# A change to a kernel

A Trainium2 kernel in raw Bass. Each change is traced through the code before it is run; then its result is given, and at the end why.

## The inputs

From the reference program:

~~~python
D_MODEL = 1024
BATCH = 1
SEQ = 512
DEPTH = 2
CHUNK = 64
N_META = 16
HEAD_DIM = 64
N_Q_HEADS = D_MODEL // HEAD_DIM
N_KV_HEADS = N_Q_HEADS // 4
GROUP = N_Q_HEADS // N_KV_HEADS
WINDOW = 128
WINDOW_CHUNKS = WINDOW // CHUNK
CONV_CH = D_MODEL
CONV_K = 31
D_FF = ((8 * D_MODEL // 3 + 127) // 128) * 128
Q_W = N_Q_HEADS * HEAD_DIM
KV_W = N_KV_HEADS * HEAD_DIM
P_IN = 2 * CONV_CH + Q_W + 2 * KV_W + 2 * D_MODEL
EPS = 1e-6
NEG = -1e30
kernel_name = "hybrid_conformer_swa_sink_meta"
_drawn_inputs = setup_inputs
def setup_inputs(seed: int = 0) -> dict:
    key = jax.random.key(seed)
    ks = jax.random.split(key, 24)
    nrm = lambda k, shape, s: jax.random.normal(k, shape, jnp.float32) * s
    gain = lambda k, shape: 1.0 + nrm(k, shape, 0.05)
    return {
        "x": nrm(ks[0], (BATCH, SEQ, D_MODEL), 1.0),
        "meta_tokens": nrm(ks[1], (N_META, D_MODEL), 1.0),
        "ffn1_norm": gain(ks[2], (DEPTH, D_MODEL)),
        "ffn1_w_in": nrm(ks[3], (DEPTH, D_MODEL, 2 * D_FF), D_MODEL ** -0.5),
        "ffn1_w_out": nrm(ks[4], (DEPTH, D_FF, D_MODEL), D_FF ** -0.5),
        "mix_norm": gain(ks[5], (DEPTH, D_MODEL)),
        "w_in": nrm(ks[6], (DEPTH, D_MODEL, P_IN), D_MODEL ** -0.5),
        "gate_bias": nrm(ks[7], (DEPTH, 2 * D_MODEL), 0.02),
        "conv_w": nrm(ks[8], (DEPTH, CONV_K, CONV_CH), CONV_K ** -0.5),
        "conv_b": nrm(ks[9], (DEPTH, CONV_CH), 0.02),
        "conv_ln_g": gain(ks[10], (DEPTH, CONV_CH)),
        "conv_ln_b": nrm(ks[11], (DEPTH, CONV_CH), 0.02),
        "conv_w_out": nrm(ks[12], (DEPTH, CONV_CH, D_MODEL), CONV_CH ** -0.5),
        "q_norm": gain(ks[13], (DEPTH, HEAD_DIM)),
        "k_norm": gain(ks[14], (DEPTH, HEAD_DIM)),
        "attn_sinks": nrm(ks[15], (DEPTH, N_Q_HEADS), 0.5),
        "attn_w_out": nrm(ks[16], (DEPTH, Q_W, D_MODEL), Q_W ** -0.5),
        "w_out": nrm(ks[17], (DEPTH, D_MODEL, D_MODEL), D_MODEL ** -0.5),
        "ffn2_norm": gain(ks[18], (DEPTH, D_MODEL)),
        "ffn2_w_in": nrm(ks[19], (DEPTH, D_MODEL, 2 * D_FF), D_MODEL ** -0.5),
        "ffn2_w_out": nrm(ks[20], (DEPTH, D_FF, D_MODEL), D_FF ** -0.5),
    }
def setup_inputs(seed=0):
    import zlib
    import numpy as np
    out = dict(_drawn_inputs(seed))
    spreads = {}
    factors = {'gate_bias': 8.0,
     'conv_b': 3.191,
     'conv_ln_b': 6.589,
     'q_norm': 8.0,
     'k_norm': 8.0,
     'attn_sinks': 8.0}
    for name, (base, spread) in spreads.items():
        noise = np.random.default_rng([zlib.crc32(name.encode()), seed]).standard_normal(out[name].shape)
        drawn = base * np.exp(spread * noise) if base else spread * noise
        out[name] = __import__('jax').numpy.asarray(drawn.astype(out[name].dtype))
    for name, factor in factors.items():
        out[name] = (out[name] * factor).astype(out[name].dtype)
    return out
~~~

## The kernel

This version passes the check below. Parts that the changes do not touch are left out, as marked.

~~~python
from contextlib import ExitStack
import concourse.bass as bass
from concourse import mybir
F32, F32R = mybir.dt.float32, mybir.dt.float32r
ACT = mybir.ActivationFunctionType
ALU = mybir.AluOpType
AX = mybir.AxisListType
P = 128
DEPTH, D, SEQ, META = 2, 1024, 512, 16
CHUNK, HD, CONV_K = 64, 64, 31
FF = 2816
NT = META + SEQ
NH = NT // 2
LAST = DEPTH - 1
KD, KF = D // P, FF // P
CHUNKS = ((0, 11), (11, KF))
# ... lines 17 to 20 left out
KP = KD // 2
# ... lines 22 to 44 left out
GB_N = 11
TAPS = (9, 8, 7, 6, 7, 8, 3, 7, 4, 5, 8)
LATE = 9
U_SLOTS = 4
LN_SUMS = 2 * KD - 1
B_MIX = 0
B_ATT = B_MIX + GROUPS * GB_N
B_CONV, B_MO = B_ATT + KD, B_ATT + 2 * KD
NBLK = B_MO + KD
T_MIX, T_ATT, T_CONV, T_MO = B_MIX, B_ATT, B_CONV, B_MO
MIX_UNITS = (6, 4, 0, 2)
# ... lines 56 to 62 stand in the diff
NPOS = 1 + NCH
SB = 3
NBAT = NPOS // SB
WK = WIN + META
NS = 2 * SB * WK
PW = max(NS, 3 * NT // 2)
MB = 2 * META
MR = SB * MB
def tap_order():
    order, active, left = [], [0], {j: 0 for j in range(KD)}
    nxt = 1
# ... lines 74 to 83 left out
ORDER = tap_order()
# ... lines 85 to 113 left out
def tensor_order():
    for s in range(STAGES):
        for c, (a, b) in enumerate(CHUNKS):
            for j in range(s * KF + a, s * KF + b):
                yield "P1", j
                if j == s * KF:
                    yield "P5", j
                    yield "P2", j
                else:
                    yield "P2", j
                    if j > s * KF + a:
                        yield "P7", j - 1
                    yield "P5", j
# ... lines 127 to 138 left out
def freed(j, part):
    s, c, i = chunk_of(j)
    product = {"A": "P2", "S12": "P6", "S43": "P7", "A22": "P4"}[part]
# ... lines 142 to 155 left out
def out_freed(s, c, m):
    if m > 2:
        return USED["out", s, c, m - 3]
    return USED[("P6", "P7", "P2")[m], s * KF + CHUNKS[c][1] - 2]
def mix_freed(l, n):
# ... lines 161 to 164 left out
    if REGION[(2 * l + 1) * KF - 1] == 0:
        return USED[("P7", "P2", "P6")[n - 1], (2 * l + 1) * KF - 1]
# ... lines 167 to 178 left out
def build(nc, x, params, qk_gain, sinks, pairs, outs6, outs5, mixes, out):
    rows = lambda w: w.rearrange("l (k p) n -> p l k n", p=P)
    ctx = ExitStack()
    with ctx:
        def sb(name, shape, dt=F32, at=ctx):
            return at.enter_context(nc.sbuf_tensor(name, shape, dt))
# ... lines 185 to 188 left out
        x7h, x7l = sb("x7h", [P, KP, 7 * NH], F32R, shared), sb("x7l", [P, KP, 7 * NH], F32R, shared)
        tmp = sb("tmp", [P, 8 * NH], at=shared)
# ... lines 191 to 193 left out
        wha = sb("wha", [P, BASE_UNITS, KP, P], F32R)
        whole = ExitStack()
        wfa = sb("wfa", [P, BASE_UNITS, KP, P], at=whole)
        whole.close()
        wla = sb("wla", [P, BASE_UNITS, KP, P], F32R)
        pw = sb("pw", [P, 2, PW])
        rms = sb("rms", [P, NT])
        t0, t1 = sb("t0", [P, NT]), sb("t1", [P, NT])
# ... lines 202 to 217 left out
        whb = sb("whb", [P, MORE_UNITS, KP, P], F32R, ffn)
        whole = ExitStack()
        wfb = sb("wfb", [P, MORE_UNITS, KP, P], at=whole)
        whole.close()
        wlb = sb("wlb", [P, MORE_UNITS, KP, P], F32R, ffn)
        raw = sb("raw", [P, 2, 4 * KP, P], at=ffn)
# ... lines 224 to 278 left out
        def of_pair(j):
            post = j // KF == STAGES - 1
            return first(post), half(post)
        def x_bank(j):
            _, c, i = chunk_of(j)
            n = CHUNKS[c][1] - CHUNKS[c][0]
            return (ptr, po[:, 2, :], po[:, 3, :])[(n - 1 - i) % 3][:, 0:of_pair(j)[1]]
        def y_bank(j):
            return pov[:, 0:of_pair(j)[1]]
        def z_bank(j):
            return po[:, 0, 0:of_pair(j)[1]]
        def scratch(j):
            w = of_pair(j)[1]
            return tmp[:, 0:2 * w], tmp[:, 2 * w:4 * w], tmp[:, 4 * w:6 * w], tmp[:, 6 * w:7 * w], tmp[:, 7 * w:8 * w]
        def x7_scratch(s, kp):
            if s == 0 and kp % 2:
                return ga[:, 0:KP, :].rearrange("p k n -> p (k n)")
            return tmp[:, :]
        def first_sq(m):
            return ga[:, KP + m % 4, :]
# ... lines 299 to 319 left out
        prm_in, first_lo, sq_used = sem("prm_in"), sem("first_lo"), sem("sq_used")
# ... lines 321 to 324 left out
        b_done, t_step, x7_hi, x7_lo = sem("b_done"), sem("t_step"), sem("x7_hi"), sem("x7_lo")
        e1_done, e5_done, e6_done = sem("e1_done"), sem("e5_done"), sem("e6_done")
        c11_taken, c12_taken = sem("c11_taken"), sem("c12_taken")
# ... lines 328 to 338 left out
        stat_ready, std_ready, rms_ready = sem("stat_ready"), sem("std_ready"), sem("rms_ready")
# ... lines 340 to 363 left out
        def norm(l, which):
            return l * 3 + which
# ... lines 366 to 372 left out
            return tok0(max(b * SB, lead(l)))
        def short(l, g, i):
            return l == LAST and (i < 2 or i > 2 and FILL[g][i - 3][0] in (GA, GB))
        @block.sync
        def _(sp):
            def load_x(k):
                sp.dma_start(resid[:, k, :], x[:, k, :]).then_inc(x_in[k], 16)
            def load_pair(j):
                j0, j1 = run_of(j)
                if j - 2 >= j0:
# ... lines 383 to 392 stand in the diff
                sp.wait_ge(blk_used, out_freed(s, c, m))
                src = (outs6, outs5)[m % 2][(count - 1) // 2, :, :, :]
                sp.dma_start(units(f32_units, u, 2)[:, 0:k, :], src).then_inc(ob_in[m % 3], 16)
            def stage(s):
                for c, (ta, tb) in enumerate(CHUNKS):
                    for t in range(ta, tb):
                        j = s * KF + t
                        if j + 2 < run_of(j)[1]:
                            load_pair(j + 2)
                        if t == tb - 2:
# ... lines 403 to 414 left out
            for l in range(DEPTH):
                stage(2 * l)
                for g in range(GROUPS):
                    sp.wait_ge(kn_ready, l * GROUPS + g + 1)
                    sp.dma_start(kw[HD:P, :], kw[0:HD, :]).then_inc(kn_dup, 16)
                sp.wait_ge(blk_used, USED["mix", l, B_CONV])
# ... lines 421 to 423 left out
            for m in range(KD):
                sp.wait_ge(res_done, (STAGES * len(CHUNKS) - 1) * KD + m + 1)
                sp.dma_start(out[:, m, :], resid[:, m, META:]).then_inc(fin_out, 16)
            sp.wait_ge(fin_out, 16 * KD)
        @block.gpsimd
        def _(pool):
# ... lines 430 to 436 left out
            def base_lo(j):
                pool.wait_ge(a_neg, j - 1)
                pool.dma_start(units(lo_units, U_A[REGION[j]], 2), pairs[j, :, KP:3 * KP, :], accum_op=ALU.add)\
                    .then_inc(a_lo[j % 2], 16)
            def base22_lo(j):
                pool.wait_ge(a22_neg, j)
                pool.dma_start(units(lo_units, U_A22[REGION[j]], 1), pairs[j, :, 0:KP, :], accum_op=ALU.add)\
# ... lines 444 to 451 left out
            def stage(s):
                for c, (ta, tb) in enumerate(CHUNKS):
                    j0, j1 = s * KF + ta, s * KF + tb
                    more = j1 < run_of(j0)[1]
                    for j in range(j0, j1):
# ... lines 457 to 479 left out
        def _(act):
# ... lines 481 to 484 left out
            def neg(l, n):
# ... lines 486 to 489 left out
                func(mix_units(lo_units, n), mix_units(hi_units, n).bitcast(F32), ACT.Copy, scale=-1.0)\
                    .then_inc(w_neg, 1)
            def base_hi(j):
                act.wait_ge(raw_in[j % 2], 16 * (j // 2 + 1))
                if freed(j, "A"):
                    act.wait_ge(blk_used, freed(j, "A"))
                hi = units(hi_units, U_A[REGION[j]], 2)
                func(hi, raw[:, j % 2, KP:3 * KP, :], ACT.Copy).then_inc(a_hi, 1)
                if j < 2:
                    return
                act.wait_ge(a_hi, j + 1)
                func(units(lo_units, U_A[REGION[j]], 2), hi.bitcast(F32), ACT.Copy, scale=-1.0).then_inc(a_neg, 1)
            def base22_hi(j):
# ... lines 503 to 506 left out
                func(hi, raw[:, j % 2, 0:KP, :], ACT.Copy).then_inc(a22_hi, 1)
# ... lines 508 to 510 left out
                func(units(lo_units, U_A22[REGION[j]], 1), hi.bitcast(F32), ACT.Copy, scale=-1.0)\
                    .then_inc(a22_neg, 1)
            def sum_hi(j, part):
                act.wait_ge(s_sum, 4 * j + 2 * part + 2)
                u = (U_S12, U_S43)[part][REGION[j]]
                func(units(hi_units, u, 2), units(f32_units, u, 2), ACT.Copy).then_inc(s_hi, 1)
            def out_hi(s, c, m):
# ... lines 518 to 521 left out
                func(units(hi_units, u, 2)[:, 0:k, :], units(f32_units, u, 2)[:, 0:k, :], ACT.Copy).then_inc(ob_hi, 1)
            def copy_e1(j):
                act.wait_ge(blk_used, USED["P1", j])
                act.wait_ge(c12_taken, j)
                if j % KF == 0:
                    act.wait_ge(t_step, 4 * KP * (j // KF + 1) - 2)
                func(scratch(j)[4], x_bank(j), ACT.Copy).then_inc(e1_done, 1)
            def copy_e5(j):
                act.wait_ge(blk_used, USED["P5", j])
                act.wait_ge(c22_taken, j)
                func(scratch(j)[3], z_bank(j), ACT.Copy).then_inc(e5_done, 1)
            def copy_e6(j):
                act.wait_ge(blk_used, USED["P6", j])
                act.wait_ge(c11_taken, j + 1)
                func(scratch(j)[4], x_bank(j), ACT.Copy).then_inc(e6_done, 1)
# ... lines 537 to 540 left out
            def inner_hi(j):
                act.wait_ge(h_done, j + 1)
                a, w = of_pair(j)
                func(hh[:, chunk_of(j)[2], a:a + 2 * w], scratch(j)[2], ACT.Copy, scale=-1.0).then_inc(h_hi, 1)
            def x7_parts(l, which, s, m, gain):
                n = norm(l, which)
                a, w = of_pair(s * KF)
                kp, odd = divmod(m, 2)
                k = s * KP + kp
                tmp = x7_scratch(s, kp)
                if s:
                    act.wait_ge(acc_done, (n - 1) * (KD + 2) + m + 1)
                if m > (1 if s else 3):
                    act.wait_ge(x7_lo, X7_PARTS * (k - (s == 0)) - 1)
                func(tmp[:, 3 * w:5 * w] if odd else tmp[:, 6 * w:8 * w], resid[:, m, a:], ACT.Identity,
# ... lines 556 to 571 stand in the diff
                func(xh[:, m, :], xm, ACT.Identity, scale=gain).then_inc(x_hi, 1)
                func(sq_m[:, s, :], xm, ACT.Square).then_inc(x_sq, 1)
            def gain_of(row, m):
                if row is None:
                    return gnext[:, bass.ds(m, 1)]
                return lp[:, bass.ds(m, 1), row:row + 1].rearrange("p a b -> p (a b)")
            def std(l, which):
                act.wait_ge(*((stat_ready, norm(l, which)) if norm(l, which) else (sq_used, KD)))
                post = drops(l, which)
                func(cols(t0[:, :], post), bank(pstat, post), ACT.Sqrt, bias=eps1[:, :], scale=1.0 / D)\
                    .then_inc(std_ready, 1)
# ... lines 583 to 589 left out
                else:
                    x7_parts(lw, ww, 2 * lw + (ww == 2), m, gain)
            def ffn(l, f):
                s = 2 * l + f
                last_chunk = len(CHUNKS) - 1
                for c, (ta, tb) in enumerate(CHUNKS):
                    j0, j1 = s * KF + ta, s * KF + tb
                    more = j1 < run_of(j0)[1]
                    for j in range(j0, j1):
                        if j == j0:
                            copy_e1(j)
# ... lines 601 to 631 stand in the diff
                            out_hi(s, c, 0)
                            if more:
                                base_hi(j1)
                        copy_e5(j)
                        if j + 1 < j1:
                            sum_hi(j + 1, 1)
                        else:
                            out_hi(s, c, 1)
                        copy_e6(j)
                        if j + 1 < j1:
                            base22_hi(j + 1)
                        inner_hi(j - 1)
                    out_hi(s, c, 2)
                    silu(j1 - 1)
                    inner_hi(j1 - 1)
                    if more:
                        sum_hi(j1, 0)
                        base22_hi(j1)
                        sum_hi(j1, 1)
                    for m in range(KD):
# ... lines 652 to 654 left out
                        if m == KD - 1 and more:
                            base_hi(j1 + 1)
# ... lines 657 to 664 left out
            func(negm[:, 0, 0:1], eps1[:, :], ACT.Copy).then_inc(pt_ready, 1)
            act.wait_ge(prm_in, 16)
            for m in range(KD):
                act.wait_ge(x_in[m], 16)
                x7_parts(0, 0, 0, m, prm[:, m, R_FFN1 * DEPTH:R_FFN1 * DEPTH + 1])
                if m == 1:
                    base_hi(0)
                if m == 3:
                    base22_hi(0)
                if m == 5:
                    sum_hi(0, 0)
            sum_hi(0, 1)
            base_hi(1)
# ... lines 678 to 689 left out
            def take_windows(l, g, b):
                act.wait_ge(tr_ready, 2 * batch(l, g, b) + 1)
                act.wait_ge(pv_done, batch(l, g, b) + 1)
                func(pt[:, 1:, :, :], ptr[:, :].rearrange("p (i h n) -> p i h n", i=2, h=2), ACT.Copy)\
                    .then_inc(pt_ready, 1)
            def take_metas(l, g, b):
                act.wait_ge(tr_ready, 2 * batch(l, g, b) + 2)
                if b:
                    func(pt[:, 0, :, :], ptr[:, 0:2 * P].rearrange("p (h n) -> p h n", h=2), ACT.Copy)
                n = MR - metas_from(l, b) * MB
                func(ptm[0:n, :], ptr[0:n, 2 * P:3 * P], ACT.Copy).then_inc(pt_ready, 1)
# ... lines 701 to 703 left out
            def take_o(l, g, b):
                act.wait_ge(pv_done, batch(l, g, b) + 2)
                dst, src = o_view(ah[:, 2 * g:2 * g + 2, :], l, b)
                func(dst, src, ACT.Copy).then_inc(o_hi, 1)
            def head_std(l, g):
                act.wait_ge(qk_stat, l * GROUPS + g + 1)
                func(two(t0[0:HD, :]), pstat[0:HD, :, 0:NH], ACT.Sqrt, bias=eps1[0:HD, :],
                     scale=1.0 / HD).then_inc(kstd_ready, 1)
                func(vw[:, :, :], ptr[:, :].rearrange("p (c d) -> p c d", d=HD), ACT.Copy)
                for i in range(SB):
                    a = i * MB
                    func(vz[a:a + META, i, 0, :], pov[a:a + META, 64:64 + HD], ACT.Copy)
                    ins = func(vz[a:a + MB, i, 1, :], pov[a:a + MB, 128:128 + HD], ACT.Copy)
# ... lines 717 to 736 left out
            for l in range(DEPTH):
                ffn(l, 0)
                for g in range(GROUPS):
# ... lines 740 to 757 left out
                    func(t0[0:HD, :], kvp[0:HD, PAD:], ACT.Square).then_inc(ksq_ready, 1)
# ... lines 759 to 807 left out
                func(cols(t0[:, :], post), bank(pstat, post), ACT.Sqrt, bias=eps1[:, :], scale=1.0 / D)\
                    .then_inc(ln_std, 1)
                block_hi(B_ATT + 6)
                for k in range(KD):
# ... lines 812 to 815 left out
                    func(xh[:, k, a:], cv[:, k, a:], ACT.Copy).then_inc(ln_hi, 1)
# ... lines 817 to 819 left out
                for m in range(KD):
                    block_hi(B_CONV + 2 + m)
                    act.wait_ge(mg_sum, l * KD + m + 1)
                    func(mh[:, m, a:], t1[:, a:], ACT.Copy).then_inc(mg_hi, 1)
                j0 = (2 * l + 1) * KF
                for m in range(KD):
                    neg(l, B_MO + 3 + m)
                    if m == 1:
                        base_hi(j0)
                    if m == 2:
                        sum_hi(j0, 0)
                    if m == 3:
                        sum_hi(j0, 1)
                    if m == 5:
                        base22_hi(j0)
                    if m == 7:
                        base_hi(j0 + 1)
# ... lines 837 to 840 left out
        def _(pe):
            mm, tr = nc.tensor.matmul, nc.tensor.transpose
            def products(l, n, out_slot, kt, mh_, ml_, begin=True, last=True, before=None, mid=None,
# ... lines 844 to 847 left out
                for k in range(k0, kt):
                    if before:
                        before(k)
                    if mid and k == (kt - 2 if before else kt // 2):
# ... lines 852 to 860 left out
            def seventh(name, j, bank, begin=True, ks=range(KP), before=None):
                part, at, operand = PRODUCT[name]
                u, w = part[REGION[j]] + at, of_pair(j)[1]
                hi, lo = units(hi_units, u, 1), units(lo_units, u, 1)
                cols7 = slice(operand * w, (operand + 1) * w)
                for kp in ks:
                    if before:
                        before(kp)
                    for p, (a, b) in enumerate(((hi, x7h), (hi, x7l), (lo, x7h))):
                        ins = mm(bank, a[:, kp, :], b[:, kp, cols7], start=begin and kp == 0 and p == 0,
                                 stop=kp == KP - 1 and p == 2, skip_group_check=True)
                if KP - 1 in ks:
                    ins.then_inc(blk_used, 1)
            def free(l, t):
                pe.wait_ge(out_taken, tile(l, t) + 1)
            def stat(l, which):
                acc = acc_m
                pe.wait_ge(acc_done, norm(l, which) * (KD + 2))
# ... lines 879 to 881 left out
            def first_stat(m):
                pe.wait_ge(x_sq, m + 1)
                for h, t, width in pieces(False):
                    ins = mm(pstat[:, h, 0:width], ones[:, :], first_sq(m)[:, t:t + width], start=m == 0,
                             stop=m == KD - 1, skip_group_check=True)
                ins.then_inc(sq_used, 1)
            def x_tile(l, which):
                return lambda k: pe.wait_ge(x_lo, l * KD + k + 1)
            def late_products(j):
# ... lines 891 to 893 left out
                seventh("P7", j, x_bank(j), begin=False)
            def last_product(j):
                pe.wait_ge(*((a22_lo[j % 2], 16 * ((j + 1) // 2)) if j else (first_lo, 2)))
                pe.wait_ge(c22_taken, j + 1)
                seventh("P4", j, x_bank(j), begin=False)
            def out_products(s, c, b, ks):
                _, u, size = out_block(s, c, b)
                hi, lo = units(hi_units, u, 2), units(lo_units, u, 2)
                j0 = s * KF + CHUNKS[c][0]
                m, k0 = b // 2, BLOCKS[b % 2][0]
                post = s == STAGES - 1
                for k in ks:
                    t = k0 + k
                    if m == 0 and t >= CHUNK_T - 2:
                        pe.wait_ge(h_lo, j0 + t + 1)
# ... lines 909 to 913 left out
                if size - 1 in ks:
                    ins.then_inc(blk_used, 1)
            def ffn(l, f):
                s, which = 2 * l + f, 2 * f
                for c, (ta, tb) in enumerate(CHUNKS):
                    j0, j1 = s * KF + ta, s * KF + tb
                    before_c = (s * len(CHUNKS) + c) * KD
                    def bank_free(m):
                        if c == 0 and s % 2:
                            pe.wait_ge(out_taken, tile(l, T_MO) + m + 3)
                        elif c or s:
                            pe.wait_ge(ffn_taken, before_c - KD + m + 1)
                    for j in range(j0, j1):
                        X, Y, Z = x_bank(j), y_bank(j), z_bank(j)
                        opening = j == s * KF
                        if j == j0:
                            bank_free(6)
                        if j > 2:
                            pe.wait_ge(c21_taken, j - 2)
                        pe.wait_ge(*((a_lo[j % 2], 16 * (j // 2)) if j > 1 else (first_lo, 2 * j + 1)))
# ... lines 934 to 958 stand in the diff
                            seventh("P1", j, X)
                            pe.wait_ge(c11_taken, j)
                            seventh("P2", j, Y)
                            if j == j0:
                                bank_free(7)
                                pe.wait_ge(c12_taken, j)
                            else:
                                late_products(j - 1)
                            pe.wait_ge(s_lo, 2 * j + 1)
                            seventh("P5", j, Z)
                        pe.wait_ge(e1_done, j + 1)
                        seventh("P6", j, X, begin=False, before=x7(3) if opening else None)
                        if j > j0:
# ... lines 972 to 974 left out
                        seventh("P3", j, Z, begin=False)
# ... lines 976 to 993 left out
            def head_stats(l, g):
                pe.wait_ge(ksq_ready, l * GROUPS + g + 1)
                pe.wait_ge(o_lo, (l * GROUPS + g) * NBAT + 1)
                for h in range(2):
                    mm(pstat[0:HD, h, 0:NH], ones[0:HD, 0:HD], t0[0:HD, h * NH:(h + 1) * NH],
# ... lines 999 to 1065 left out
            def mixer_in(l):
                for g in range(GROUPS):
# ... lines 1068 to 1071 left out
                    before = g - 1
# ... lines 1073 to 1077 left out
                    if g:
                        mids[0] = do(lambda: F(2, before))
                        ends[0] = do(lambda: V(2, before))
                    else:
                        mids[0] = do(lambda: stat(l, 1))
                    for i in range(GB_N):
# ... lines 1084 to 1087 left out
                        products(l, B_MIX + n, ps(n), KD, xh, xl, mid=mids.get(i),
                                 before=x_tile(l, 1) if n == 0 else None, post=short(l, g, i))
# ... lines 1090 to 1102 left out
            for l in range(DEPTH):
# ... lines 1104 to 1118 left out
                for m in range(KD):
                    free(l, T_CONV + m)
                    products(l, B_CONV + m, ps(m), KD, xh, xl, post=post,
                             before=(lambda k: pe.wait_ge(ln_lo, l * KD + k + 1)) if m == 0 else None)
                for m in range(KD):
                    free(l, T_MO + m)
                    products(l, B_MO + m, ps(m), KD, mh, ml, post=post,
                             before=(lambda k: pe.wait_ge(mg_lo, l * KD + k + 1)) if m == 0 else None)
                ffn(l, 1)
        @block.vector
        def _(dve):
# ... lines 1130 to 1139 left out
            def x_lo_part(l, which, m, s, gain):
                n = norm(l, which)
                dve.wait_ge(x_hi, l * KD + m + 1)
                stt(xl[:, m, :], resid[:, m, :], gain, xh[:, m, :].bitcast(F32), ALU.mult, ALU.subtract)\
# ... lines 1144 to 1146 left out
                dve.wait_ge(x_sq, n * KD + m + 1)
                dve.wait_ge(acc_done, (n - 1) * (KD + 2) + m + 2)
                tt(acc_m[:, t:], acc_m[:, t:], sq_m[:, m % 2, t:], ALU.add).then_inc(acc_done, 1)
            def x7_operands(l, which, s, m):
                n = norm(l, which)
                a, w = of_pair(s * KF)
                kp, odd = divmod(m, 2)
                scr7 = x7_scratch(s, kp)
                part = lambda i, o=1: scr7[:, i * w:(i + o) * w]
                t3, t2, t4, b21, b22, t1, b11, b12 = (part(i) for i in range(8))
                k = s * KP + kp
# ... lines 1158 to 1180 stand in the diff
                tile4 = lambda i: raw[:, j % 2, i * KP:(i + 1) * KP, :]
                s12 = units(f32_units, U_S12[REGION[j]], 2)
                if freed(j, "S12"):
                    dve.wait_ge(blk_used, freed(j, "S12"))
                tt(s12[:, 0:KP, :], tile4(0), tile4(3), ALU.add).then_inc(s_sum, 1)
                dve.wait_ge(s_sum, 4 * j + 1)
                tt(s12[:, KP:, :], tile4(1), s12[:, 0:KP, :], ALU.add).then_inc(s_sum, 1)
            def sum43(j):
                tile4 = lambda i: raw[:, j % 2, i * KP:(i + 1) * KP, :]
                s12 = units(f32_units, U_S12[REGION[j]], 2)
                s43 = units(f32_units, U_S43[REGION[j]], 2)
                if freed(j, "S43"):
                    dve.wait_ge(blk_used, freed(j, "S43"))
                dve.wait_ge(s_sum, 4 * j + 2)
                tt(s43[:, 0:KP, :], tile4(2), s12[:, KP:, :], ALU.add).then_inc(s_sum, 1)
                tt(s43[:, KP:, :], tile4(1), tile4(3), ALU.add).then_inc(s_sum, 1)
            def sum_lo(j, part):
                dve.wait_ge(s_hi, 2 * j + part + 1)
                if part == 0:
                    dve.wait_ge(s_sum, 4 * j + 3)
                u = (U_S12, U_S43)[part][REGION[j]]
                tt(units(lo_units, u, 2), units(f32_units, u, 2), units(hi_units, u, 2).bitcast(F32), ALU.subtract)\
                    .then_inc(s_lo, 1)
            def out_lo(s, c, m):
# ... lines 1205 to 1208 left out
                tt(units(lo_units, u, 2)[:, 0:k, :], units(f32_units, u, 2)[:, 0:k, :],
                   units(hi_units, u, 2)[:, 0:k, :].bitcast(F32), ALU.subtract).then_inc(ob_lo, 1)
            def first_base_lo(part, j):
                a, z, first_unit, n = (KP, 3 * KP, U_A, 2) if part == "A" else (0, KP, U_A22, 1)
                dve.wait_ge(a_hi if part == "A" else a22_hi, j + 1)
                u = first_unit[REGION[j]]
                tt(units(lo_units, u, n), raw[:, j, a:z, :], units(hi_units, u, n).bitcast(F32), ALU.subtract)\
                    .then_inc(first_lo, 1)
            for k in range(KD):
# ... lines 1218 to 1220 left out
                if k == 3:
                    sum12(0)
                    sum43(0)
                if k == 5:
                    sum_lo(0, 0)
            sum_lo(0, 1)
            first_base_lo("A22", 0)
            first_base_lo("A", 1)
            def layer_params(l):
                dve.wait_ge(x_sq, norm(l, 0) * KD + KD)
                dve.wait_ge(x7_lo, (2 * l + 1) * KP * X7_PARTS)
# ... lines 1232 to 1240 left out
                nc.vector.tensor_copy(lp[:, :, R_CW:], prm[:, :, bass.ds(l * CONV_K + TB_CONV, CONV_K)])
                if l < LAST:
                    nc.vector.tensor_copy(gnext[:, :], prm[:, :, bass.ds(l + R_FFN1 * DEPTH + 1, 1)].rearrange(
                        "p k o -> p (k o)"))
                nc.vector.tensor_copy(lgkq[:, :], gkq[:, bass.ds(l, 1)])
                nc.vector.tensor_copy(lsink[:, :, :], sink[:, bass.ds(l, 1), :, :].rearrange(
                    "p l g h -> p (l g) h")).then_inc(lay0, 1)
                dve.wait_ge(lay0, l + 1)
                ts(lsink[:, :, :], lsink[:, :, :], -1.0, None, ALU.mult)
                ts(lp[:, :, R_GA:R_GB + 1], lp[:, :, R_GA:R_GB + 1], 0.5, None, ALU.mult).then_inc(lay, 1)
# ... lines 1251 to 1260 stand in the diff
                if h == 0:
                    dve.wait_ge(blk_used, USED["P2", j])
                    dve.wait_ge(e1_done, j + 1)
                    dve.wait_ge(silu_done, j)
                    if j % KF == 0:
                        dve.wait_ge(x7_lo, (j // KF + 1) * KP * X7_PARTS)
                    tt(g, y_bank(j), copy, ALU.add).then_inc(c11_taken, 1)
                else:
                    dve.wait_ge(blk_used, USED["P3", j])
                    dve.wait_ge(e6_done, j + 1)
                    tt(g, z_bank(j), copy, ALU.add).then_inc(c12_taken, 1)
            def gate_norm(j, h):
# ... lines 1273 to 1278 stand in the diff
                dve.wait_ge(blk_used, USED["P7", j])
                dve.wait_ge(e5_done, j + 1)
                if j:
                    dve.wait_ge(h_lo, j)
                tt(scratch(j)[2][:, w:], x_bank(j), scratch(j)[3], ALU.add).then_inc(c22_taken, 1)
            def inner(j):
                w = of_pair(j)[1]
                _, silu, h, _, _ = scratch(j)
                dve.wait_ge(blk_used, USED["P4", j])
                dve.wait_ge(silu_done, j + 1)
                tt(h[:, 0:w], x_bank(j), silu[:, 0:w], ALU.mult).then_inc(c21_taken, 1)
                dve.wait_ge(c22_taken, j + 1)
                tt(h[:, w:], h[:, w:], silu[:, w:], ALU.mult).then_inc(h_done, 1)
            def inner_lo(j):
                a, w = of_pair(j)
                i = chunk_of(j)[2]
                dve.wait_ge(h_hi, j + 1)
                stt(hl[:, i, a:a + 2 * w], scratch(j)[2], -1.0, hh[:, i, a:a + 2 * w].bitcast(F32), ALU.mult,
                    ALU.subtract).then_inc(h_lo, 1)
            def ffn(l, f):
                s = 2 * l + f
                post = s == STAGES - 1
                for c, (ta, tb) in enumerate(CHUNKS):
                    j0, j1 = s * KF + ta, s * KF + tb
                    more = j1 < run_of(j0)[1]
                    for j in range(j0, j1):
                        if j == s * KF:
# ... lines 1306 to 1315 stand in the diff
                            sum_lo(j + 1, 1)
                            continue
                        if j + 1 < j1:
# ... lines 1319 to 1325 stand in the diff
                            sum_lo(j + 1, 0)
                            sum_lo(j + 1, 1)
                        else:
                            out_lo(s, c, 0)
                        if j > j0:
                            inner(j - 1)
                        if j + 1 == j1:
                            out_lo(s, c, 1)
                        gate_sum(j, 1)
                        gate_norm(j, 1)
                        if j > j0:
                            inner_lo(j - 1)
# ... lines 1338 to 1341 left out
                    inner(j1 - 1)
                    inner_lo(j1 - 1)
# ... lines 1344 to 1347 left out
                    for m in range(KD):
                        if f == 0 and c == 0 and m == 3:
                            layer_params(l)
                        if m == 0 and more:
                            sum43(j1)
# ... lines 1353 to 1355 left out
                        if m in (1, 2) and more:
                            sum_lo(j1, m - 1)
# ... lines 1358 to 1361 left out
                        stt(cols(t0[:, :], post), slot(ps(m), post), 0.5, cols(rms[:, :], post), ALU.mult, ALU.mult)\
# ... lines 1363 to 1365 left out
                        tt(resid[:, m, a:], resid[:, m, a:], t0[:, a:], ALU.add).then_inc(res_done, 1)
                        if last and f == 0:
                            x_lo_part(l, 1, m, m % 2, lp[:, m, R_MIX:R_MIX + 1])
                        elif last and lw < DEPTH:
                            x7_operands(lw, 0, s + 1, m)
            def mixer_out(l):
                j0 = (2 * l + 1) * KF
                post = l == LAST
                nc.vector.memset(acc_m, 0.0).then_inc(acc_done, 2)
                for m in range(KD):
                    if m == 1:
                        sum12(j0)
                        sum43(j0)
                    if m in (2, 3):
                        sum_lo(j0, m - 2)
# ... lines 1381 to 1395 left out
            def take(l, g, i):
# ... lines 1397 to 1400 left out
                elif i == 2:
                    dst = kvp[:, PAD:]
                else:
                    kind, j = FILL[g][i - 3]
                    if kind == A:
                        if j >= U_SLOTS:
                            dve.wait_ge(conv_step, l * KD * CONV_K + STEP_OF[j - U_SLOTS, CONV_K - 1])
                        stt(two(ub[:, j % U_SLOTS, CONV_K - 1:]), slot(ps(n)), 0.5, two(rms[:, :]),
# ... lines 1409 to 1412 left out
                tt(cols(dst, post), slot(ps(n), post), cols(rms[:, :], post), ALU.mult).then_inc(out_taken, 1)
# ... lines 1414 to 1424 left out
            def head_rms(l, g):
                n = l * GROUPS + g
                dve.wait_ge(kstd_ready, n + 1)
                nc.vector.reciprocal(t0[0:HD, :], t0[0:HD, :]).then_inc(krms_ready, 1)
                dve.wait_ge(krms_ready, n + 1)
                k, r = kvp[0:HD, PAD:], t0[0:HD, :]
# ... lines 1431 to 1437 left out
            def query_rms(l, g):
                n = l * GROUPS + g
                dve.wait_ge(qstd_ready, n + 1)
                nc.vector.reciprocal(qrms[:, :, :], qstd[:, :, :]).then_inc(qrms_ready, 1)
# ... lines 1442 to 1444 left out
            def row_max(l, g, b):
# ... lines 1446 to 1453 left out
                nc.vector.tensor_reduce(smax[:, :, :].rearrange("p i h -> p h i"), scr, AX.X,
# ... lines 1455 to 1462 left out
                tt(sdif[:, :, :], negm[:, :, :], ns, ALU.subtract).then_inc(m_ready, 1)
            def norm_p(l, g, b):
# ... lines 1465 to 1468 left out
                nc.vector.reciprocal(rden[:, :, :], rden[:, :, :]).then_inc(den_step, 1)
# ... lines 1470 to 1482 left out
            def o_lo_part(l, g, b):
                dve.wait_ge(o_hi, (l * GROUPS + g) * NBAT + b + 1)
                a, z = o_from(l, b), tok0(b * SB + SB - 1) + CHUNK
                src = pov[:, 0:384].rearrange("p (j n) -> p j n", j=2)[:, :, 0:z - a]
                js = slice(2 * g, 2 * g + 2)
                tt(al[:, js, a:z], src, ah[:, js, a:z].bitcast(F32), ALU.subtract).then_inc(o_lo, 1)
            for l in range(DEPTH):
                ffn(l, 0)
                nc.vector.memset(ub[:, :, 0:CONV_K - 1], 0.0)
                nc.vector.memset(kvp[:, 0:PAD], 0.0)
# ... lines 1493 to 1499 stand in the diff
                        if i == 9:
                            o_lo_part(l, g, 0)
                        take(l, g, i)
                        if i == 1 and g:
                            o_lo_part(l, g - 1, 2)
                        if i == 3:
                            head_rms(l, g)
                        if i == 4:
                            query_rms(l, g)
                        if i == 5:
# ... lines 1510 to 1533 left out
                late = len(ORDER) - tap
                taps(l, tap, tap + min(late, LATE))
                if late > LATE:
# ... lines 1537 to 1540 left out
                for k in range(1, KD):
# ... lines 1542 to 1545 left out
                    if k == max(1, min(LATE - late, KD - 1)) and late <= LATE:
# ... lines 1547 to 1565 left out
                nc.vector.reciprocal(rms[:, a:], t0[:, a:]).then_inc(ln_r, 1)
                dve.wait_ge(ln_r, l + 1)
                take_att(4)
                for k in range(KD + 1):
                    if k < KD:
                        tt(cv[:, k, a:], cv[:, k, a:], rms[:, a:], ALU.mult).then_inc(ln_y, 1)
                    if k:
                        dve.wait_ge(ln_hi, l * KD + k)
                        tt(xl[:, k - 1, a:], cv[:, k - 1, a:], xh[:, k - 1, a:].bitcast(F32), ALU.subtract)\
# ... lines 1575 to 1579 left out
                for m in range(KD):
# ... lines 1581 to 1588 left out
                    tt(ml[:, m, a:], t1[:, a:], mh[:, m, a:].bitcast(F32), ALU.subtract).then_inc(mg_lo, 1)
# ... lines 1590 to 1636 left out
~~~

## The check

Each version is built for the chip and then run in the instruction-level simulator with its race detector on. The run must end, and the outputs must be finite and agree with the reference within bounds. A version can fail by a data race, a semaphore race, a deadlock, NaN or inf, wrong values, a read of memory that it has not written, or a refusal by the build. The simulator fills memory that was never written with NaN and refuses most reads of bytes that still belong to an earlier tile.

## Change 1, to the kernel above

~~~diff
--- before.py
+++ after.py
@@ -56,7 +56,7 @@
 OUT_UNITS = ((2, 4, 0), (10, 12, 8))
 U_A, U_S12, U_S43, U_A22 = (0, 8), (2, 10), (4, 12), (6, 7)
 BASE_UNITS, MORE_UNITS = 8, 6
-T1, B11, B21, B22, T3, T2, T4 = range(7)
+B21, B22, T1, B11, T3, T2, T4 = range(7)
 X7_PARTS = 3
 PRODUCT = {"P1": (U_A, 0, B11), "P2": (U_A, 1, B21), "P3": (U_S43, 0, B22), "P4": (U_A22, 0, T4),
            "P5": (U_S12, 0, T1), "P6": (U_S12, 1, T2), "P7": (U_S43, 1, T3)}
@@ -383,10 +383,12 @@
                     sp.wait_ge(a_hi, j - 1)
                     sp.wait_ge(s_sum, 4 * (j - 1))
                 if j in (2, 3):
-                    sp.wait_ge(first_lo, j)
+                    sp.wait_ge(first_lo, 2 * j - 3)
                 sp.dma_start(raw[:, j % 2, KP:4 * KP, :], pairs[j, :, KP:4 * KP, :]).then_inc(raw_in[j % 2], 16)
                 if j - 2 >= j0:
                     sp.wait_ge(a22_hi, j - 1)
+                if j == 2:
+                    sp.wait_ge(first_lo, 2)
                 sp.dma_start(raw[:, j % 2, 0:KP, :], pairs[j, :, 0:KP, :]).then_inc(raw22_in[j % 2], 16)
             def load_out(s, c, m):
                 count, u, k = out_block(s, c, m)
@@ -556,16 +558,17 @@
                      scale=gain).then_inc(b_done, 1)
                 if odd:
                     act.wait_ge(b_done, s * KD + m + 1)
-                    func(x7h[:, kp, 2 * w:4 * w], tmp[:, 3 * w:5 * w], ACT.Copy).then_inc(x7_hi, 1)
+                    n = 2 if s else 4
+                    func(x7h[:, kp, 0:n * w], tmp[:, 3 * w:(3 + n) * w], ACT.Copy).then_inc(x7_hi, n // 2)
                 if s == 0 and m > 3:
                     act.wait_ge(sq_used, m - 3)
                 func(sq_m[:, m % 2, a:] if s else first_sq(m), resid[:, m, a:], ACT.Square).then_inc(x_sq, 1)
                 if odd:
                     act.wait_ge(t_step, 4 * k + 4)
                     func(x7h[:, kp, 4 * w:7 * w], tmp[:, 0:3 * w], ACT.Copy).then_inc(x7_hi, 1)
-                else:
+                elif s:
                     act.wait_ge(t_step, 4 * k + 1)
-                    func(x7h[:, kp, 0:2 * w], tmp[:, 5 * w:7 * w], ACT.Copy).then_inc(x7_hi, 1)
+                    func(x7h[:, kp, 2 * w:4 * w], tmp[:, 5 * w:7 * w], ACT.Copy).then_inc(x7_hi, 1)
             def x_parts(l, which, m, s, gain):
                 act.wait_ge(acc_done, (norm(l, which) - 1) * (KD + 2) + m + 1)
                 xm = resid[:, m, :]
@@ -601,31 +604,36 @@
                             copy_e5(j)
                             if j == s * KF:
                                 std(l, 2 * f)
+                                base_hi(j + 2)
                                 copy_e6(j)
                                 sum_hi(j + 1, 0)
+                                sum_hi(j + 1, 1)
+                                copy_e1(j + 1)
                             else:
                                 sum_hi(j + 1, 0)
                                 copy_e6(j)
-                            sum_hi(j + 1, 1)
-                            base_hi(j + 2)
-                            if j == s * KF:
-                                copy_e1(j + 1)
+                                sum_hi(j + 1, 1)
+                                base_hi(j + 2)
                             base22_hi(j + 1)
                             continue
                         if j == s * KF + 1:
                             silu(j - 1)
                             copy_e5(j)
+                            copy_e6(j)
                             sum_hi(j + 1, 0)
-                            copy_e6(j)
                             sum_hi(j + 1, 1)
                             base_hi(j + 2)
+                            inner_hi(j - 1)
                             base22_hi(j + 1)
-                            inner_hi(j - 1)
                             continue
                         silu(j - 1)
-                        if j + 1 < j1:
+                        if j == s * KF + 2:
+                            copy_e1(j)
                             sum_hi(j + 1, 0)
-                        copy_e1(j)
+                        else:
+                            if j + 1 < j1:
+                                sum_hi(j + 1, 0)
+                            copy_e1(j)
                         if j + 2 < j1:
                             base_hi(j + 2)
                         elif j + 1 == j1:
@@ -934,25 +942,29 @@
                         if opening:
                             def x7(part):
                                 return lambda kp: pe.wait_ge(x7_lo, X7_PARTS * (s * KP + kp) + part)
-                            def square_sum(m):
+                            def tile_pair(kp):
                                 if s == 0:
-                                    first_stat(m)
-                            for kp in range(KP):
-                                square_sum(2 * kp)
-                                seventh("P1", j, X, ks=range(kp, kp + 1), before=x7(1))
-                                if kp == KP - 1:
-                                    break
-                                square_sum(2 * kp + 1)
-                                if j and kp == 0:
-                                    pe.wait_ge(c11_taken, j)
-                                seventh("P2", j, Y, ks=range(kp, kp + 1), before=x7(2))
+                                    first_stat(2 * kp)
+                                    first_stat(2 * kp + 1)
+                                x7(1)(kp)
+                            early, late = range(KP - 1), range(KP - 1, KP)
+                            seventh("P1", j, X, ks=early, before=tile_pair)
+                            if j:
+                                pe.wait_ge(c11_taken, j)
+                            seventh("P2", j, Y, ks=early, before=x7(2))
+                            if s:
+                                seventh("P1", j, X, ks=late, before=x7(1))
                             pe.wait_ge(s_lo, 2 * j + 1)
                             bank_free(7)
                             if j:
                                 pe.wait_ge(c12_taken, j)
-                            seventh("P5", j, Z)
-                            square_sum(KD - 1)
-                            seventh("P2", j, Y, ks=range(KP - 1, KP), before=x7(2))
+                            if s:
+                                seventh("P5", j, Z)
+                            else:
+                                seventh("P5", j, Z, ks=early)
+                                seventh("P1", j, X, ks=late, before=tile_pair)
+                                seventh("P5", j, Z, ks=late)
+                            seventh("P2", j, Y, ks=late, before=x7(2))
                             if s:
                                 stat(l, which)
                         else:
@@ -1158,23 +1170,23 @@
                 def low(n, i, at, o):
                     dve.wait_ge(x7_hi, X7_PARTS * k + n)
                     tt(x7l[:, kp, i * w:(i + o) * w], part(at, o), x7h[:, kp, i * w:(i + o) * w].bitcast(F32),
-                       ALU.subtract).then_inc(x7_lo, 1)
+                       ALU.subtract).then_inc(x7_lo, o // 2)
                 dve.wait_ge(b_done, s * KD + m + 1)
                 if not odd:
                     tt(t1, b11, b12, ALU.subtract).then_inc(t_step, 1)
                     if s:
                         add_squares(n, m, a)
-                    low(1, T1, 5, 2)
+                        low(1, T1, 5, 2)
                     return
                 tt(t3, b22, b12, ALU.subtract).then_inc(t_step, 1)
                 dve.wait_ge(t_step, 4 * k + 1)
                 stt(t2, t1, -1.0, b22, ALU.mult, ALU.subtract).then_inc(t_step, 1)
                 dve.wait_ge(t_step, 4 * k + 3)
                 stt(t4, t2, -1.0, b21, ALU.mult, ALU.subtract).then_inc(t_step, 1)
-                low(2, B21, 3, 2)
-                low(3, T3, 0, 3)
+                low(2, B21, 3, 2 if s else 4)
                 if s:
                     add_squares(n, m, a)
+                low(3, T3, 0, 3)
             def sum12(j):
                 dve.wait_ge(raw_in[j % 2], 16 * (j // 2 + 1))
                 dve.wait_ge(raw22_in[j % 2], 16 * (j // 2 + 1))
@@ -1251,10 +1263,18 @@
                 dve.wait_ge(lay, l + 1)
             def ready(l, n):
                 dve.wait_ge(blk_used, USED["mix", l, n])
+            def rms_turns(s):
+                return 2 * s + (s + 1) // 2
             def rms_of(l, which):
                 dve.wait_ge(std_ready, norm(l, which) + 1)
                 t = first(drops(l, which))
                 nc.vector.reciprocal(rms[:, t:], t0[:, t:]).then_inc(rms_ready, 1)
+            def rms_half(l, s, h):
+                if h == 0:
+                    dve.wait_ge(std_ready, norm(l, 2 * (s % 2)) + 1)
+                a, w = of_pair(s * KF)
+                nc.vector.reciprocal(rms[:, a + h * w:a + (h + 1) * w], t0[:, a + h * w:a + (h + 1) * w])\
+                    .then_inc(rms_ready, 1)
             def gate_sum(j, h):
                 w = of_pair(j)[1]
                 g, copy = scratch(j)[0][:, h * w:(h + 1) * w], scratch(j)[4]
@@ -1273,6 +1293,8 @@
                 a, w = of_pair(j)
                 g = scratch(j)[0][:, h * w:(h + 1) * w]
                 dve.wait_ge((c11_taken, c12_taken)[h], j + 1)
+                if j % KF == 0:
+                    dve.wait_ge(rms_ready, rms_turns(j // KF) + h + 1)
                 tt(g, g, rms[:, a + h * w:a + (h + 1) * w], ALU.mult).then_inc(gate_done, 1)
             def up2(j):
                 w = of_pair(j)[1]
@@ -1306,10 +1328,10 @@
                             gate_sum(j, 0)
                             sum12(j + 1)
                             sum43(j + 1)
+                            rms_half(l, s, 0)
                             gate_sum(j, 1)
                             sum_lo(j + 1, 0)
-                            rms_of(l, 2 * f)
-                            dve.wait_ge(rms_ready, norm(l, 2 * f) + 1)
+                            rms_half(l, s, 1)
                             gate_norm(j, 0)
                             gate_norm(j, 1)
                             up2(j)
@@ -1319,7 +1341,16 @@
                             sum12(j + 1)
                         gate_sum(j, 0)
                         gate_norm(j, 0)
-                        if j > j0 and j != s * KF + 1:
+                        if j == s * KF + 1:
+                            sum43(j + 1)
+                            gate_sum(j, 1)
+                            sum_lo(j + 1, 0)
+                            inner(j - 1)
+                            gate_norm(j, 1)
+                            sum_lo(j + 1, 1)
+                            inner_lo(j - 1)
+                            continue
+                        if j > j0:
                             up2(j - 1)
                         if j + 1 < j1:
                             sum43(j + 1)
@@ -1493,7 +1524,7 @@
                 nc.vector.memset(kw[0:HD, META:META + CHUNK], 0.0)
                 nc.vector.memset(vz[:, :, :, :], 0.0)
                 rms_of(l, 1)
-                dve.wait_ge(rms_ready, norm(l, 1) + 1)
+                dve.wait_ge(rms_ready, rms_turns(2 * l + 1))
                 tap, inputs = 0, 0
                 for g in range(GROUPS):
                     for i in range(GB_N):
~~~

### Trace

1. Hunks in order.
- Operand numbers: B21=0, B22=1, T1=2, B11=3; T3, T2, T4 stay 4, 5, 6. Touches the columns of `x7h`/`x7l` that PRODUCT selects.
- sync `load_pair`: the `first_lo` threshold is 2j-3 for j=2,3, with a wait for 2 before the second transfer of j=2. Touches `raw`.
- ACT `x7_parts`: for s=0 one copy of four operands in the odd turn, `x7_hi` +2; the even-turn copy and its `t_step` wait remain only for s>0.
- ACT `ffn`: order of base_hi, sum_hi, copy_e1, copy_e6 and inner_hi in the first three turns.
- PE opening: P1, P2, P5 and the square sums regrouped by `early` and `late`.
- DVE `x7_operands`: `low` counts o//2; for s=0 the even `low` goes and the odd one covers four operands; `low(3)` moves after add_squares.
- DVE rms: two halves, `rms_turns`, new waits in gate_norm, the `rms_ready` threshold in the mixer.
- DVE `ffn`: the turn j=s*KF+1 is written out on its own.

2. Layout. Scratch parts are t3=0, t2=1, t4=2, b21=3, b22=4, t1=5, b11=6, b12=7. For s=0 the copy `x7h[:, kp, 0:4w]` from `tmp[:, 3w:7w]` gives B21, B22, T1, B11 in slots 0..3, matching the new numbers. For s>0, 3:5 goes to 0:2 and 5:7 goes to 2:4. `low(2, B21, 3, 4)` subtracts the same slots, and `low(1, T1, 5, 2)` writes slots 2:4. The layout is consistent everywhere it is used.

3. Counts. For s=0, `x7_hi` gets 2+1 per pair and `x7_lo` gets 4//2+3//2 = 3. For s>0 each is 1+1+1. X7_PARTS=3 holds. `low(2,...)` waits for 3k+2, reached by the one increment of 2. The PE wait for 3k+1 is met at 3k+2, which covers B11 and T1 as well.

4. Who writes what the merged copy reads? Part 5, t1, is written by VectorE: `tt(t1, b11, b12, ALU.subtract).then_inc(t_step, 1)`, in the even turn, after `b_done`. The other three parts of the copy are ScalarE's own outputs. In the old code the read of part 5 stood behind `act.wait_ge(t_step, 4 * k + 1)`. That wait is now under `elif s:` and is skipped for s=0.

5. First pair by hand, s=0, kp=0, scratch `tmp`, w=264 if NH is the width. ScalarE m=0: Identity into parts 6:8, `b_done`=1; Square into first_sq(0), `x_sq`=1; neither branch after it applies. VectorE m=0: waits for `b_done` 1, writes t1, `t_step`=1, returns. ScalarE m=1: `x_in[1]`, Identity into parts 3:5, `b_done`=2, `act.wait_ge(b_done, 2)`, then the copy of parts 3..6. The `b_done` wait is for ScalarE's own increment. The copy and the t1 subtraction touch `tmp[:, 5w:6w]` with no wait from ScalarE on VectorE.

6. Does another wait order them indirectly? `x_in` comes from a DMA. The `x7_lo` wait needs m>3, so m=0..3 have none. `sq_used` comes after the copy and only for m>3. The wait `t_step` 4k+4 also comes after the copy. base_hi(0), base22_hi(0) and the other inserted work wait for raw transfers or VectorE sums only after the m=1 copy. For kp=0 no path exists from the `t_step` increment to the copy.

7. A middle pair: kp=2, m=4 and 5. The wait is `x7_lo` ≥ 3*(2-1)-1 = 2, which proves pair 0 finished its low part, not that pair 2's t1 is written. At m=5 the threshold is the same. The sq_used wait of m=4 (value 1) concerns PE's use of a square. Last pair, kp=3: `x7_lo` ≥ 5, pair 1. The same hole remains. ScalarE and VectorE are separate instruction streams that synchronize only through semaphores, as the Trainium skill's architecture page says, so elapsed time does not close this.

8. Would the value at least be there? VectorE's t1 needs one half-width subtraction after `b_done`=1, while ScalarE still has a Square and an Identity of full width to run. Stale or unwritten bytes are therefore unlikely in simulated time; the access is an unordered write and read of the same bytes, which the race detector reports.

9. Scratch reuse. m=4 overwrites parts 6:8 after `x7_lo` 2, the low part of pair 0 over parts 3:7; t3 read b12 ahead of it on VectorE, and t4's last source read is covered by `t_step` waits before `x7_hi` 3. `low(3)` reads parts 0:3, which among the x7 turns only VectorE rewrites, and at s=0 its own wait for `t_step` 5 in pair 1 stands between `low(3)` of pair 0 and t3 of pair 2. This closes.

10. Sync thresholds. j=2 overwrites raw slot 0: the upper part needs base A of pair 0, `first_lo` 1, and the lower part needs A22, value 2. j=3 needs A of pair 1, value 3 = 2*3-3. The PE waits `2*j+1` and `(first_lo, 2)` agree with that order; A22 of pair 1 goes by `a22_lo`, per `last_product`. The place of the first increment is in left-out lines 1218 to 1220.

11. PE opening, s=0. P1 early takes square sums 0..5, needing `x_sq` 6; ScalarE m=7 needs `sq_used` 4, so no cycle shows. P5 waits for `s_lo` 1, from sum_lo(0, 0) at k=5, fed by sum_hi(0, 0) at m=5. P1 late takes sums 6 and 7 and `x7_lo` 10, reached at 11. P5's start at kp=0 and stop at kp=3 remain in order; P1 in bank X and P5 in Z do not share the `start` flag. For s>0 P1 late precedes P5. Nothing here hangs.

12. rms counts. rms_turns gives 0, 3, 5, 8 for s=0..3. Increments before those stages: 0; 2+1=3; 5; 7, and mixer 1 makes 8. Mixer waits are rms_turns(1)=3 and rms_turns(3)=8. gate_norm waits for +1 and +2, each from its half. These close.

13. Reordered turns. ScalarE base_hi(2) before copy_e6(0) needs the transfer behind `a_hi` 1, `s_sum` 4 and `first_lo` 1, all earlier. In turn 1 inner(0) waits for P4 of pair 0 and silu, and inner_hi(0) follows in ScalarE's list; no cycle appears in the printed lines. In `x7_operands` for s>0, add_squares needs `x_sq`, issued by ScalarE ahead of its T copy, so moving `low(3)` back blocks nothing.

14. Weighing. The layout, the counts and the reordered turns hold as far as printed. The merged s=0 copy lost `act.wait_ge(t_step, 4 * k + 1)` and reads t1 written by VectorE with no order, at the first pair on every schedule. A refusal by the build is not indicated, and reading unwritten t1 is less likely given the timing in step 8. The forecast is a data race between VectorE's t1 write and ScalarE's copy in `x7_parts(0, 0, 0, 1, ...)`.

Verdict before the run: it fails with a data race (chance of passing: 4 in 100).

### Result

The version failed with a data race.

~~~text
RaceCondition: Single-core race (core 0)
READ(tmp) without proper synchronization with prior op WRITE(tmp) which is DVE instruction #7, but this READ is only synchronized with DVE instructions through #0.
Prior Instruction I-24854 : DVE TensorTensor wait:S[b_done]>=1 out=[dt.float32@tmp_set+1320:[[2112, 128], [1, 264]]] in=[dt.float32@tmp_set+1584:[[2112, 128], [1, 264]], dt.float32@tmp_set+1848:[[2112, 128], [1, 264]]] op=AluOpType.subtract  update:S[t_step]++1
Current Instruction I-1690 : ACT Activation out=[dt.float32r@x7h_set:[[7392, 128], [1, 1056]]] in=[dt.float32@tmp_set+792:[[2112, 128], [1, 1056]], 0, 1, 0] func=ActivationFunctionType.Copy  update:S[x7_hi]+=2
~~~

## Trying a fix

Trace step 4 found this fault: the prior write at `tmp_set+1320` (5 × 264) is t1, waiting `b_done` 1, and the ScalarE read of 1056 columns from 792 (3 × 264), adding 2 to `x7_hi`, is the merged copy. A repair must supply `t_step` 4k+1 before that copy.

~~~diff
--- before.py
+++ after.py
@@ -559,4 +559,5 @@
                 if odd:
                     act.wait_ge(b_done, s * KD + m + 1)
+                    act.wait_ge(t_step, 4 * k + 1)
                     n = 2 if s else 4
                     func(x7h[:, kp, 0:n * w], tmp[:, 3 * w:(3 + n) * w], ACT.Copy).then_inc(x7_hi, n // 2)
~~~

The first increment of each pair on `t_step` is t1's, so 4k+1 orders t1 before the copy for every s=0 pair. For s>0 the even turn has already passed the same wait. VectorE writes t1 needing only `b_done` of the even turn and earlier pairs' copies, so no cycle arises, and no count changes. The remaining risk is a second fault in the reordered first turns, whose left-out lines could not be checked. Chance of passing: 80 in 100.

The patched version passed the check.

The run confirms that one wait on `t_step` cures the race, with every merged copy and reordering kept; the patched version was not run on a chip. For s>0 the wait repeats the even turn's and adds no order. The forecast's "needing only" is false: `sum12(0)` and `sum_lo(0, 0)` also stand ahead of later t1 writes, though without a cycle. No hunk was tested alone, and the printed code shows no second place to mend.

## Why change 1 failed

The rule is in the Trainium skill's architecture page: engines run independently, synchronize only through semaphores, and unsynced access to the same memory is a real hazard. Before the change, the even-turn wait `act.wait_ge(t_step, 4 * k + 1)` protected the read of t1, and it now stands under `elif s:`. A chip could copy a stale t1; whether it would with this timing was not tested.

The trace in hindsight. Steps 4 to 6 decided it, and the message confirms the w=264 that step 5 assumed. Step 10 left the place of the first `first_lo` increment to left-out lines, and step 13 closed the reordered turns only on the printed ones. The patched version keeps all those reorderings and passes, which settles them together for the simulator, none of them alone. Step 8's view that the value would probably be there agrees with the message for the first pair, which names VectorE's write as the prior operation.

To carry over. When copies from a shared scratch are merged, list the engine that wrote each part of the wider source, and check that the new copy is ordered after each write, its own engine's included (here by `b_done`), above all when an old wait moves under a condition.
